# A change to a kernel

A Trainium2 kernel in raw Bass. Each change is traced through the code before it is run; then its result is given, and at the end why.

## The inputs

From the reference program:

~~~python
D_MODEL = 1024
BATCH = 1
SEQ = 256
DEPTH = 1
HEAD_DIM = 64
MOBA_HEADS = 8
SB_HEADS = 8
MOBA_WIDTH = MOBA_HEADS * HEAD_DIM
SB_WIDTH = SB_HEADS * HEAD_DIM
MOBA_BLOCK = 256
MOBA_TOPK = 3
MOBA_Q_CHUNK = 16
SB_Q_BLOCK = 128
MEM_TOKENS = 256
X_HEADS = 4
X_HEAD_DIM = 128
X_WIDTH = X_HEADS * X_HEAD_DIM
D_FF = 4 * D_MODEL
IN_COLS = 3 * MOBA_WIDTH + 3 * SB_WIDTH + 2 * D_MODEL
RMS_EPS = 1e-6
NEG = -1e30
kernel_name = "hybrid_moba_stickbreak_gated_block"
_drawn_inputs = setup_inputs
def setup_inputs(seed: int = 0) -> dict:
    key = jax.random.key(seed)
    ks = jax.random.split(key, 20)
    def w(k, shape, fan_in):
        return jax.random.normal(k, shape, jnp.float32) * (fan_in ** -0.5)
    def gain(k, shape):
        return 1.0 + 0.02 * jax.random.normal(k, shape, jnp.float32)
    L = DEPTH
    return {
        "x": jax.random.normal(ks[0], (BATCH, SEQ, D_MODEL), jnp.float32),
        "mem": jax.random.normal(ks[1], (BATCH, MEM_TOKENS, D_MODEL), jnp.float32),
        "g_mix": gain(ks[2], (L, D_MODEL)),
        "w_in": w(ks[3], (L, D_MODEL, IN_COLS), D_MODEL),
        "w_br_moba": w(ks[4], (L, MOBA_WIDTH, D_MODEL), MOBA_WIDTH),
        "w_br_sb": w(ks[5], (L, SB_WIDTH, D_MODEL), SB_WIDTH),
        "w_out": w(ks[6], (L, D_MODEL, D_MODEL), D_MODEL),
        "g_cross": gain(ks[7], (L, D_MODEL)),
        "g_mem": gain(ks[8], (L, D_MODEL)),
        "w_xq": w(ks[9], (L, D_MODEL, X_WIDTH), D_MODEL),
        "w_xkv": w(ks[10], (L, D_MODEL, 2 * X_WIDTH), D_MODEL),
        "w_xo": w(ks[11], (L, X_WIDTH, D_MODEL), X_WIDTH),
        "g_mlp": gain(ks[12], (L, D_MODEL)),
        "w_up": w(ks[13], (L, D_MODEL, D_FF), D_MODEL),
        "w_down": w(ks[14], (L, D_FF, D_MODEL), D_FF),
        "g_final": gain(ks[15], (D_MODEL,)),
    }
def setup_inputs(seed=0):
    import zlib
    import numpy as np
    out = dict(_drawn_inputs(seed))
    spreads = {}
    factors = {'g_mix': 5.273, 'g_cross': 8.0, 'g_mem': 8.0, 'g_mlp': 9.989, 'g_final': 8.056}
    for name, (base, spread) in spreads.items():
        noise = np.random.default_rng([zlib.crc32(name.encode()), seed]).standard_normal(out[name].shape)
        drawn = base * np.exp(spread * noise) if base else spread * noise
        out[name] = __import__('jax').numpy.asarray(drawn.astype(out[name].dtype))
    for name, factor in factors.items():
        out[name] = (out[name] * factor).astype(out[name].dtype)
    return out
~~~

## The kernel

This version passes the check below. Parts that the changes do not touch are left out, as marked.

~~~python
import concourse.bass as bass
from concourse import mybir
from contextlib import ExitStack
P = 128
def weight_chunks(width, xw, d, ff):
    qkv, at = 3 * width, {}
    cols = [("w_in", 0, 8, base + 256 * j, 256) for base in (0, qkv) for j in range(4)]
    cols += [("w_in", 4 * j, 4, base, 512) for base in (2 * width, qkv + 2 * width) for j in range(2)]
    at["gate"] = len(cols)
    cols += [("w_in", 0, 8, 2 * qkv + 256 * j, 256) for j in range(2 * d // 256)]
    mem_k = [("w_xkv", 0, 8, 256 * j, 256) for j in range(2)]
    mem_v = [("w_xkv", 4 * j, 4, xw, 512) for j in range(2)]
    at["mem_k0"] = len(cols)
    cols += [mem_k[0]]
    at["branch"] = len(cols)
    cols += [(w, 0, 4, 512 * n, 512) for n in range(2) for w in ("w_br_moba", "w_br_sb")]
    at["out"] = len(cols)
    cols += [("w_out", 2 * j, 2, 0, 1024) for j in range(4)]
    at["mem_k1"], at["mem_v0"], at["xq"], at["mem_v1"] = (len(cols) + j for j in (0, 1, 2, 4))
    cols += [mem_k[1], mem_v[0]] + [("w_xq", 0, 8, 256 * j, 256) for j in range(2)] + [mem_v[1]]
    at["xo"] = len(cols)
    cols += [("w_xo", 2 * j, 2, 0, 1024) for j in range(2)]
    at["up"] = len(cols)
    pairs = ff // 256
# ... lines 25 to 31 left out
def hybrid_layer(nc, x, front, mem, memT, g_final, weights, ff, out):
    fp32, f32r = mybir.dt.float32, mybir.dt.float32r
    ACT, ALU = mybir.ActivationFunctionType, mybir.AluOpType
    AX = mybir.AxisListType.X
    SEQ, D = x.shape[1], x.shape[2]
    TOK = SEQ // P
    KT = D // P
    HEADS, DH = 8, 64
    WIDTH = HEADS * DH
    XH, XDH = 4, 128
    XW = XH * XDH
    RING, RAW = 4, 6
    CH = 2048
    PAIRS = ff // (2 * P)
    EPS, NEG = 1e-6, -1e30
# ... lines 47 to 49 left out
    MK = [at_chunk["mem_k0"], at_chunk["mem_k1"]]
    MV = [at_chunk["mem_v0"], at_chunk["mem_v1"]]
    LAST = len(chunks) - 1
    BODY = 12
    PER = BODY // 2
    ITERS = (PAIRS - 4) // PER
# ... lines 56 to 58 left out
    def up_chunk(u):
        return UP0 + max(2 * u - 1, 0)
    def down_chunk(u):
        return min(UP0 + 2 * u + 2, LAST)
    A21, A11, A22, A12, S3, S1, S2, S4 = range(8)
    D1, D2 = S3, S1
    B11, B22, B21, B12 = range(4)
    T1, T3, T2, T4 = range(4)
    H = 512
    GAINS = 32
    FIRST, PAIR, HEAD_PIECES = 2, 2, KT + 1
    HALVES = [(c, k0, k0 + 4) for c in (2, 3) for k0 in (0, 4)]
    def first_half(c):
        return HEAD_PIECES + c - 2
    def piece_of(k):
        return k if k < FIRST else k + 1
    FRONT = [2 * SEQ + GAINS, 2 * SEQ, 2 * SEQ] + (KT - FIRST) * [3 * SEQ] + 4 * [CH // 2]
    def front_piece(j):
        begin = P * sum(FRONT[:j])
        return front[begin:begin + P * FRONT[j]].rearrange("(p n) -> p n", p=P)
    ctx = ExitStack()
    with ctx:
        at = [(nc.sbuf_base + 31) // 32 * 32]
        def place(name, shape, dt=fp32, over=None):
            size = 4
            for s in shape[1:]:
                size *= s
            offset = at[0] if over is None else over
            t = nc.alloc_sbuf_tensor_at(name, shape, dt, offset=offset)
            if over is None:
                at[0] += (size + 31) // 32 * 32
            return t, offset
        def sb(name, shape, dt=fp32, over=None):
            return place(name, shape, dt, over)[0]
        def skip_to(place_in_512):
            at[0] += (place_in_512 - at[0]) % 512
        def by_tokens(name, step, place_in_512):
            skip_to(place_in_512)
            return place(name, [P, KT, SEQ + step // 4], f32r)
        def sem(name):
            return ctx.enter_context(nc.semaphore(name))
# ... lines 100 to 102 left out
        res = sb("res", [P, TOK, D])
# ... lines 104 to 125 left out
        gfin = sb("gfin", [P, D], over=o)
        gateT, o = place("gateT", [P, 16, SEQ])
        xs = sb("xs", [P, TOK, D], over=o)
# ... lines 129 to 154 left out
        scratch = sb("scratch", [P, 4, 512], over=o + 8192)
        v_form = sb("v_form", [P, 512], over=o + 16384)
        w_form = sb("w_form", [P, 512], over=o + 18432)
        gains_room, o = place("gains_room", [P, GAINS])
        HEAD = KT * 3 * SEQ
        head_all = sb("head_all", [P, HEAD + GAINS], over=o - 4 * HEAD)
        gT = head_all[:, HEAD:HEAD + GAINS]
        def piece(j):
            ends = HEAD - 2 * SEQ * min(j, PAIR + 1) - 3 * SEQ * max(j - PAIR - 1, 0)
            return head_all[:, ends - (2 if j <= PAIR else 3) * SEQ:ends]
        def x_in_head(k):
            return piece(piece_of(k))[:, 0:SEQ]
        def w_in_head(k):
            return piece(piece_of(k))[:, SEQ:].rearrange("p (c n) -> p c n", n=SEQ)
        def w_tile(t, k):
            return t[:, 0:1 if k < FIRST else 2, k * SEQ:k * SEQ + SEQ]
# ... lines 171 to 180 left out
        neg_rstd = sb("neg_rstd", [P, 2])
        stat = sb("stat", [P, 5, 2])
        var = sb("var", [P, 5, 2])
        rstd = sb("rstd", [P, 5, 2])
# ... lines 185 to 188 left out
        x3_ms = sb("x3_ms", [P, TOK, 2])
# ... lines 190 to 195 left out
        X, MEM, X1, X2, X3 = range(5)
        G_MIX, G_CROSS, G_MEM, G_MLP = range(0, 32, 8)
        banks = ctx.enter_context(nc.psum_tensor("bank", [P, 8, 512], fp32))
        bank = [banks[:, i, :] for i in range(8)]
        MO_S, MO_PT, SB_Z, ATT_O = (2, 3), (6, 0), (4, 5), 7
        WARM_UP = 8
        V_BANKS, MV_BANKS, X_S, X_PT = ((0, 1), (6, 7)), (5, 2), (0, 1, 3, 6), (7, 4, 3, 6)
        X_ROW_BANK, MEM_ROW_BANK = 7, 7
        P3, P4, P5, P2, P1, P6, P7 = 1, 2, 3, 5, 4, 6, 7
        X3_BANKS = (P4, P5, P2, P3)
        def UP_BANK(u):
            return (6, 1)[u] if u < 2 else 0
        x_in = [sem(f"x_in{t}") for t in range(TOK)]
        raw_in = [sem(f"raw_in{s}") for s in range(RAW)]
        head_arrived = [sem(f"head_arrived{j}") for j in range(HEAD_PIECES - 2)] + [raw_in[1], raw_in[0]]
        half_in = [sem("half_of_chunk2_in"), raw_in[2], sem("half_of_chunk3_in"), raw_in[3]]
        piece_hi, piece_lo = sem("piece_hi"), sem("piece_lo")
        diag_ready, row_done, row_ready = sem("diag_ready"), sem("row_done"), sem("row_ready")
        memT_in, mem_in, gfin_in = sem("memT_in"), sem("mem_in"), sem("gfin_in")
        stored = sem("stored")
# ... lines 216 to 218 left out
        w_hi_ready, w_lo_ready, w_used = sem("w_hi_ready"), sem("w_lo_ready"), sem("w_used")
        half_ready, sumsq_act, sumsq_dve = sem("half_ready"), sem("sumsq_act"), sem("sumsq_dve")
        rstd_ready = sem("rstd_ready")
        NAMES = {X: "x", MEM: "mem", X1: "x1", X2: "x2"}
# ... lines 223 to 236 left out
        x_s, x_biased, x_exp, x_normed = sem("x_s"), sem("x_biased"), sem("x_exp"), sem("x_normed")
        x_t, x_pt, x_av, xo_hi, xo_lo = sem("x_t"), sem("x_pt"), sem("x_av"), sem("xo_hi"), sem("xo_lo")
        up_hi, up_lo, down_hi, down_lo = sem("up_hi"), sem("up_lo"), sem("down_hi"), sem("down_lo")
        t_made, t13_hi, t24_hi, t_lo_done = sem("t_made"), sem("t13_hi"), sem("t24_hi"), sem("t_lo_done")
        u_relu, u_sq, s_made, f_hi_done, f_lo_done = (sem(n) for n in ("u_relu", "u_sq", "s_made", "f_hi_done",
                                                                      "f_lo_done"))
        r2_ready, p1_scaled, p1_added = (sem(n) for n in ("r2_ready", "p1_scaled", "p1_added"))
        x2_sumsq, p_done, p1_out, v_made = sem("x2_sumsq"), sem("p_done"), sem("p1_out"), sem("v_made")
        tile_done, x3_ready, gained = sem("tile_done"), sem("x3_ready"), sem("gained")
        pool_gained = sem("pool_gained")
        fin, fin_act = sem("fin"), sem("fin_act")
        block = ctx.enter_context(nc.Block())
        @block.sync
        def _(sp):
            def load(c, slot, used=None):
                if used is not None:
                    sp.wait_ge(w_used, used)
                sp.dma_start(raw[:, slot, :], weights[bass.ds(c, 1), :, :].rearrange("c p n -> (c p) n"))\
                    .then_inc(raw_in[slot], 16)
            for j in range(HEAD_PIECES):
                dst = piece(j) if j else head_all[:, HEAD - 2 * SEQ:HEAD + GAINS]
                sp.dma_start(dst, front_piece(j)).then_inc(head_arrived[j], 16)
            for i, (c, k0, k1) in enumerate(HALVES):
                sp.dma_start(raw[:, c, k0 * SEQ:k1 * SEQ], front_piece(HEAD_PIECES + i)).then_inc(half_in[i], 16)
            for t in range(TOK):
                sp.dma_start(res[:, t, :], x[0, t * P:(t + 1) * P, :]).then_inc(x_in[t], 16)
            for c in range(4, LOOP0):
                load(c, c % RAW, c - RAW + 1 if c >= RAW else None)
                if c == 8:
                    sp.dma_start(mem_tok[:, :, :], mem[0, :, :].rearrange("(t p) d -> p t d", p=P)).then_inc(mem_in, 16)
                if c == 9:
                    sp.wait_ge(sumsq_act, 1)
                    sp.wait_ge(sumsq_dve, 1)
                    sp.dma_start(memT_raw[:, :, :], memT[:, :, :]).then_inc(memT_in, 16)
            with sp.Fori(0, ITERS) as i:
                for c in range(LOOP0, LOOP0 + BODY):
                    load(BODY * i + c, c % RAW, BODY * i + (c - RAW + 1))
            load(LAST, LAST % RAW, LAST - RAW + 1)
            sp.wait_ge(x_av, XH)
            sp.dma_start(gfin[:, :], g_final.rearrange("(a d) -> a d", a=1).to_broadcast([P, D])).then_inc(gfin_in, 16)
            sp.wait_ge(fin, 1)
            sp.dma_start(out[0, 0:P, 512:1024], xs[:, 0, 512:1024]).then_inc(stored, 16)
            sp.wait_ge(fin_act, 1)
            sp.dma_start(out[0, 0:P, 0:512], xs[:, 0, 0:512]).then_inc(stored, 16)
            sp.wait_ge(fin, 2)
            sp.wait_ge(fin_act, 2)
            sp.dma_start(out[0, P:2 * P, :], xs[:, 1, :]).then_inc(stored, 16)
            sp.wait_ge(stored, 16 * 3)
        @block.gpsimd
        def _(pool):
            steps = [0]
            def step(ins):
                steps[0] += 1
                ins.then_inc(pool_step, 1)
                pool.wait_ge(pool_step, steps[0])
            nc.gpsimd.memset(half[:, :], -0.5).then_inc(half_ready, 1)
            step(nc.gpsimd.memset(ident[:, :], 0.0))
            nc.gpsimd.affine_select(out=ident[:, :], in_=ident[:, :], compare_op=ALU.not_equal, fill=1.0, base=0,
                                    pattern=[[-1, P]], channel_multiplier=1).then_inc(ident_ready, 1)
            def rsqrt(n, t0=0, t1=TOK):
                step(nc.gpsimd.tensor_scalar(var[:, n, t0:t1], stat[:, n, t0:t1], 1.0 / D, EPS, ALU.mult, ALU.add))
                nc.gpsimd.tensor_tensor(rstd[:, n, t0:t1], var[:, n, t0:t1], half[:, t0:t1], ALU.pow)\
                    .then_inc(rstd_ready, 1)
            pool.wait_ge(half_ready, 1)
            pool.wait_ge(sumsq_act, 1)
            pool.wait_ge(sumsq_dve, 1)
            rsqrt(X)
            step(nc.gpsimd.memset(neg_ones, -1.0))
            nc.gpsimd.affine_select(out=neg_tri_r[:, :], in_=neg_ones, compare_op=ALU.is_ge, fill=0.0, base=0,
                                    pattern=[[-1, P]], channel_multiplier=1).then_inc(masks_ready, 1)
            step(nc.gpsimd.memset(future_r[:, :, :].bitcast(fp32), 0.0))
            step(nc.gpsimd.affine_select(out=future_r[:, :, :], in_=future_r[:, :, :].bitcast(fp32),
                                         compare_op=ALU.is_gt, fill=NEG, base=0, pattern=[[0, 2], [1, P]],
                                         channel_multiplier=-1))
            nc.gpsimd.tensor_copy(ident_r[:, :], ident[:, :]).then_inc(masks_ready, 1)
            step(nc.gpsimd.iota(alibi[:, 0, :], pattern=[[1, SEQ]], base=-P, channel_multiplier=-1,
                                allow_small_or_imprecise_dtypes=True))
            for h in range(HEADS - 1, -1, -1):
                step(nc.gpsimd.tensor_scalar(alibi[:, h, :], alibi[:, 0, :], 2.0 ** (-8.0 * (h + 1) / HEADS), 0.0,
                                             ALU.mult, ALU.add))
            for h in range(HEADS):
                last = nc.gpsimd.affine_select(out=alibi[:, h, :], in_=alibi[:, h, :], compare_op=ALU.is_ge, fill=NEG,
                                               base=P, pattern=[[-1, SEQ]], channel_multiplier=1)
                last.then_inc(alibi_ready, 1)
            pool.wait_ge(sumsq_dve, 2)
            rsqrt(MEM)
            pool.wait_ge(sumsq_dve, 3)
            rsqrt(X1)
            def x3_rstd(t):
                pool.wait_ge(sumsq_act, 2 * t + 3)
                step(nc.gpsimd.tensor_scalar(var[:, X3, t:t + 1], x3_ms[:, t, 1:2], x3_ms[:, t, 0:1], EPS, ALU.add,
                                             ALU.add))
                nc.gpsimd.tensor_tensor(rstd[:, X3, t:t + 1], var[:, X3, t:t + 1], half[:, 0:1], ALU.pow)\
                    .then_inc(rstd_ready, 1)
            pool.wait_ge(p1_scaled, 1)
            nc.gpsimd.tensor_tensor(res[:, 1, 0:512], res[:, 1, 0:512], relu[:, :], ALU.add).then_inc(p1_added, 1)
            pool.wait_ge(gfin_in, 16)
            pool.wait_ge(x3_ready, 1)
            nc.gpsimd.tensor_tensor(xs[:, 0, 0:512], res[:, 0, 0:512], gfin[:, 0:512], ALU.mult).then_inc(pool_gained, 1)
            x3_rstd(0)
            x3_rstd(1)
        T_AT = {X1: [(b, m) for b in (0, 1, 6, 7) for m in range(2)],
                X2: [(0, 0), (1, 0), (7, 0), (4, 0), (2, 0), (2, 1), (3, 0), (3, 1)]}
        def t_tile(n, k):
            b, m = T_AT[n][k]
            return bank[b][:, SEQ * m:SEQ * m + SEQ]
        def bank_full(n, k):
            return 1 + max(j for j in range(KT) if T_AT[n][j][0] == T_AT[n][k][0])
        def flat(t):
            return t.rearrange("p b t -> p (b t)")
        def sb_weights(p):
            return (sb_aT, sb_aT1, sb_aT, sb_t)[p]
        @block.scalar
        def _(act):
            copy = nc.scalar.activation
            nc.scalar.preload_act_table_set("natural_log_exp_and_others")
            def split_hi(slot, rslot, arrived, used):
                act.wait_ge(raw_in[rslot], arrived)
                if used is not None:
                    act.wait_ge(w_used, used)
                copy(w_hi[:, slot, :], raw[:, rslot, :], ACT.Copy).then_inc(w_hi_ready, 1)
            def split(c):
                split_hi(c % RING, c % RAW, 16 * (c // RAW + 1), c - RING + 1 if c >= RING else None)
            def high_T(n, k, dst, g):
                act.wait_ge(transposed[n], bank_full(n, k))
                copy(dst[:, k, :], t_tile(n, k), ACT.Copy, scale=gT[:, g + k:g + k + 1]).then_inc(hi_done[n], 1)
            def high_in(n, k, dst, whole, g):
                copy(dst[:, k, :], whole[:, k, :], ACT.Copy, scale=gT[:, g + k:g + k + 1])\
                    .then_inc(hi_done[n], 1)
            def head_high(k):
                act.wait_ge(head_arrived[piece_of(k)], 16)
                copy(hT_hi[:, k, :], x_in_head(k), ACT.Copy, scale=gT[:, G_MIX + k:G_MIX + k + 1])\
                    .then_inc(hi_done[X], 1)
                ready, n = (piece_hi, 1) if k < KT - 1 else (w_hi_ready, 2)
                copy(w_tile(w_hi, k), w_in_head(k), ACT.Copy).then_inc(ready, n)
            for k in range(FIRST):
                head_high(k)
            act.wait_ge(head_arrived[PAIR], 16)
            copy(w_hi[:, 1, 0:2 * SEQ], piece(PAIR), ACT.Copy).then_inc(piece_hi, 1)
            for k in range(FIRST, KT):
                head_high(k)
            for i, (c, k0, k1) in enumerate(HALVES):
                cols = slice(k0 * SEQ, k1 * SEQ)
                act.wait_ge(half_in[i], 16)
                copy(w_hi[:, c, cols], raw[:, c, cols], ACT.Copy).then_inc((piece_hi, w_hi_ready)[i % 2], 1)
            act.wait_ge(x_in[0], 16)
            copy(xs[:, 0, :], res[:, 0, :], ACT.Square, accum_out=stat[:, X, 0:1]).then_inc(sumsq_act, 1)
            for c in range(4, 12):
                split(c)
            act.wait_ge(rstd_ready, 1)
            def v_out(b):
                act.wait_ge(w_used, 10 + 2 * b)
                for t in range(TOK):
                    copy(v_tok[:, t, b * WIDTH:(b + 1) * WIDTH], bank[V_BANKS[b][t]][:, :], ACT.Copy,
                         scale=rstd[:, X, t:t + 1]).then_inc(v_evac, 1)
            def att_high(p):
                act.wait_ge(sb_av, p + 1)
                copy(aT_hi[:, p:p + 5:4, :], bank[ATT_O].rearrange("p (b q) -> p b q", b=2), ACT.Copy)\
                    .then_inc(att_hi, 1)
# ... lines 396 to 483 left out
            def arrived(c, i):
                act.wait_ge(raw_in[c % RAW], 16 * (BODY // RAW) * i + 16 * (c // RAW + 1))
            def high_up(u, i=0):
                c = up_chunk(u)
                arrived(c, i)
                act.wait_ge(w_used, BODY * i + (c - RING + 1))
                copy(w_hi[:, c % RING, :], raw[:, c % RAW, :], ACT.Copy).then_inc(up_hi, 1)
            def high_down(u, i=0, cols=3 * H):
                c = down_chunk(u)
                arrived(c, i)
                act.wait_ge(w_used, BODY * i + (c - RING + 1))
                copy(w_hi[:, c % RING, 0:cols], raw[:, c % RAW, 0:cols], ACT.Copy).then_inc(down_hi, 1)
            def high_t13(u, i=0):
                act.wait_ge(t_made, 3 * PER * i + (3 * u + 1))
                if u >= 2:
                    act.wait_ge(w_used, BODY * i + (down_chunk(u - 2) + 1))
                copy(t_hi[:, u % 2, 0:2 * H], t_sum[:, u % 2, 0:2 * H], ACT.Copy).then_inc(t13_hi, 1)
            def high_t24(u, i=0):
                act.wait_ge(t_made, 3 * PER * i + (3 * u + 3))
                copy(t_hi[:, u % 2, 2 * H:4 * H], t_sum[:, u % 2, 2 * H:4 * H], ACT.Copy).then_inc(t24_hi, 1)
            def square_relu(u, i=0):
                act.wait_ge(w_used, BODY * i + (up_chunk(u) + 1))
                copy(relu[:, :], bank[UP_BANK(u)][:, :], ACT.Relu).then_inc(u_relu, 1)
                if u >= 1:
                    act.wait_ge(f_lo_done, PER * i + u)
                act.wait_ge(u_relu, PER * i + (u + 1))
                copy(forms[:, 0:4 * P], relu[:, :], ACT.Square).then_inc(u_sq, 1)
            def high_forms(u, i=0, made=3, upto=8):
                act.wait_ge(s_made, 3 * PER * i + (3 * u + made))
                first = P if upto == 8 else 0
                copy(f_hi[:, u % 2, first:upto * P], forms[:, first:upto * P], ACT.Copy).then_inc(f_hi_done, 1)
            def mlp_step(u, i=0):
                if u > 1:
                    high_forms(u - 1, i)
                high_t13(u, i)
                high_down(u, i)
                square_relu(u, i)
                high_t24(u, i)
                high_up(u + 2, i)
# ... lines 523 to 544 left out
            act.wait_ge(x2_ready, TOK)
            for t in range(TOK):
                copy(xs[:, t, :], res[:, t, :], ACT.Square, accum_out=stat[:, X2, t:t + 1]).then_inc(x2_sumsq, 1)
            square_relu(u + 1)
            high_forms(u + 1, made=1, upto=6)
            act.wait_ge(p_done, 1)
            copy(p1_copy[:, :], bank[P1][:, :], ACT.Copy).then_inc(p1_out, 1)
            act.wait_ge(r2_ready, 1)
            copy(relu[:, :], bank[P1][:, :], ACT.Copy, scale=rstd[:, X2, 1:2]).then_inc(p1_scaled, 1)
            for t in range(TOK):
                for c in range(2):
                    act.wait_ge(x3_ready, 2 * t + c + 1)
                    copy(scratch[:, 2 * t + c, :], res[:, t, 512 * c:512 * c + 512], ACT.Square, scale=D ** -0.5,
                         accum_out=x3_ms[:, t, c:c + 1]).then_inc(sumsq_act, 1)
            act.wait_ge(pool_gained, 1)
            act.wait_ge(rstd_ready, 4)
            copy(xs[:, 0, 0:512], xs[:, 0, 0:512], ACT.Copy, scale=rstd[:, X3, 0:1]).then_inc(fin_act, 1)
            act.wait_ge(gained, 1)
            act.wait_ge(rstd_ready, 5)
            copy(xs[:, 1, 0:512], xs[:, 1, 0:512], ACT.Copy, scale=rstd[:, X3, 1:2]).then_inc(fin_act, 1)
        @block.vector
        def _(dve):
            steps = [0]
            def step(ins):
                steps[0] += 1
                ins.then_inc(dve_step, 1)
                dve.wait_ge(dve_step, steps[0])
            sub = ALU.subtract
            def low(dst, whole, high):
                return nc.vector.tensor_tensor(dst, whole, high.bitcast(fp32), sub)
            def split_lo(slot, rslot, hi):
                dve.wait_ge(w_hi_ready, hi)
                low(w_lo[:, rslot, :], raw[:, rslot, :], w_hi[:, slot, :]).then_inc(w_lo_ready, 1)
            def split(c):
                split_lo(c % RING, c % RAW, c + 1)
            def low_T(n, k, hi, lo, g):
                dve.wait_ge(hi_done[n], bank_full(n, k))
                nc.vector.scalar_tensor_tensor(lo[:, k, :], t_tile(n, k), gT[:, g + k:g + k + 1],
                                               hi[:, k, :].bitcast(fp32), ALU.mult, sub).then_inc(lo_done[n], 1)
            def sum_squares(scratch, src, n, t):
                return nc.vector.tensor_tensor_reduce(out=scratch, in0=src, in1=src, scale=1.0, scalar=0.0,
                                                      op0=ALU.mult, op1=ALU.add, accum_out=stat[:, n, t:t + 1])
            def low_in(n, k, hi, lo, whole, g):
                dve.wait_ge(hi_done[n], k + 1)
                nc.vector.scalar_tensor_tensor(lo[:, k, :], whole[:, k, :], gT[:, g + k:g + k + 1],
                                               hi[:, k, :].bitcast(fp32), ALU.mult, sub).then_inc(lo_done[n], 1)
            def head_low(k):
                dve.wait_ge(head_arrived[piece_of(k)], 16)
                dve.wait_ge(hi_done[X], k + 1)
                nc.vector.scalar_tensor_tensor(hT_lo[:, k, :], x_in_head(k), gT[:, G_MIX + k:G_MIX + k + 1],
                                               hT_hi[:, k, :].bitcast(fp32), ALU.mult, sub).then_inc(lo_done[X], 1)
                dve.wait_ge(*((piece_hi, piece_of(k) + 1) if k < KT - 1 else (w_hi_ready, 2)))
                ready, n = (piece_lo, 1) if k < KT - 1 else (w_lo_ready, 2)
                low(w_tile(w_lo, k), w_in_head(k), w_tile(w_hi, k)).then_inc(ready, n)
            def diagonal(n, rows):
                dve.wait_ge(rstd_ready, rows)
                for t in range(TOK):
                    last = nc.vector.tensor_scalar(rstd_diag[:, t * P:(t + 1) * P], ident[:, :], rstd[:, n, t:t + 1],
                                                   -1.0, ALU.mult, ALU.mult)
                last.then_inc(diag_ready, 1)
            def spread(dst, b, rows):
                dve.wait_ge(row_done, rows)
                nc.vector.tensor_copy(dst[:, :], bank[b][:, 0:SEQ]).then_inc(row_ready, 1)
            def halves_of(t):
                return t.rearrange("p (a n) -> p a n", a=2)
            def twice(row):
                return row.rearrange("p (a n) -> p a n", a=1).to_broadcast([P, 2, SEQ])
# ... lines 612 to 622 left out
            dve.wait_ge(x_in[1], 16)
            sum_squares(xs[:, 1, :], res[:, 1, :], X, 1).then_inc(sumsq_dve, 1)
            dve.wait_ge(ident_ready, 1)
            diagonal(X, 1)
# ... lines 627 to 639 left out
            def att_low(p):
                dve.wait_ge(att_hi, p + 1)
                low(aT_lo[:, p:p + 5:4, :], bank[ATT_O].rearrange("p (b q) -> p b q", b=2), aT_hi[:, p:p + 5:4, :])\
                    .then_inc(att_lo, 1)
# ... lines 644 to 676 left out
            def gate_out(h):
                dve.wait_ge(w_used, GATE0 + h + 1)
                nc.vector.tensor_tensor(gateT[:, 2 * h:2 * h + 2, :], halves_of(bank[h % 2][:, :]),
                                        twice(rstd_row[:, :]), ALU.mult).then_inc(gate_evac, 1)
# ... lines 681 to 705 left out
            def mem_k_out(i, b):
                dve.wait_ge(row_ready, 2)
                dve.wait_ge(w_used, MK[i] + 1)
                nc.vector.tensor_tensor(mkT[:, 2 * i:2 * i + 2, :], halves_of(bank[b][:, :]), twice(mem_row[:, :]),
                                        ALU.mult).then_inc(mk_evac, 1)
# ... lines 711 to 733 left out
            def wait_tile(t, c, n, used):
                i = 2 * t + c
                dve.wait_ge(*((tile_done, 3 * n + i + 1) if i < 3 else (w_used, used)))
            def add_residual(n, used, banks, done):
                for t in range(TOK):
                    for c in range(2):
                        wait_tile(t, c, n, used)
                        s = res[:, t, 512 * c:512 * c + 512]
                        last = nc.vector.tensor_tensor(s, bank[banks[2 * t + c]][:, :], s, ALU.add)
                    last.then_inc(done, 1)
# ... lines 744 to 771 left out
            def blocks(t, n):
                return t.rearrange("p (b n) -> p b n", n=n)
            def sum_t13(u, i=0):
                c = down_chunk(u)
                dve.wait_ge(raw_in[c % RAW], 16 * (BODY // RAW) * i + 16 * (c // RAW + 1))
                if u >= 2:
                    dve.wait_ge(w_used, BODY * i + (down_chunk(u - 2) + 1))
                b = raw[:, c % RAW, :]
                b12 = b[:, H * B12:H * B12 + H].rearrange("p (a n) -> p a n", a=1).to_broadcast([P, 2, H])
                nc.vector.tensor_tensor(blocks(t_sum[:, u % 2, 0:2 * H], H), blocks(b[:, 0:2 * H], H), b12, ALU.add)\
                    .then_inc(t_made, 1)
            def sum_t(u, t, b, t_in, made, i=0):
                c = down_chunk(u)
                dve.wait_ge(t_made, 3 * PER * i + made)
                nc.vector.tensor_tensor(t_sum[:, u % 2, H * t:H * t + H], raw[:, c % RAW, H * b:H * b + H],
                                        t_sum[:, u % 2, H * t_in:H * t_in + H], ALU.add).then_inc(t_made, 1)
            def sum_t2(u, i=0):
                sum_t(u, T2, B22, T1, 3 * u + 1, i)
            def sum_t4(u, i=0):
                sum_t(u, T4, B21, T2, 3 * u + 2, i)
# ... lines 792 to 804 left out
            def low_up(u, i=0):
                c = up_chunk(u)
                dve.wait_ge(up_hi, PER * i + (u + 1))
                low(w_lo[:, c % RAW, :], raw[:, c % RAW, :], w_hi[:, c % RING, :]).then_inc(up_lo, 1)
            def low_down(u, a, b, made, i=0):
                c = down_chunk(u)
                dve.wait_ge(down_hi, PER * i + (u + 1))
                dve.wait_ge(t_made, 3 * PER * i + made)
                cols = slice(H * a, H * b)
                low(w_lo[:, c % RAW, cols], raw[:, c % RAW, cols], w_hi[:, c % RING, cols]).then_inc(down_lo, 1)
            def low_t(u, i=0):
                dve.wait_ge(t13_hi, PER * i + (u + 1))
                dve.wait_ge(t24_hi, PER * i + (u + 1))
                low(t_lo[:, u % 2, :], t_sum[:, u % 2, :], t_hi[:, u % 2, :]).then_inc(t_lo_done, 1)
            def form(n, of):
                return forms[:, n * P:n * P + of * P]
            def form_s31(u, i=0):
                dve.wait_ge(u_sq, PER * i + (u + 1))
                a21 = form(A21, 1).rearrange("p (a n) -> p a n", a=1).to_broadcast([P, 2, P])
                nc.vector.tensor_tensor(blocks(form(S3, 2), P), a21, blocks(form(A11, 2), P), sub).then_inc(s_made, 1)
            def form_s2(u, i=0):
                dve.wait_ge(s_made, 3 * PER * i + (3 * u + 1))
                nc.vector.tensor_tensor(form(S2, 1), form(A11, 1), form(S1, 1), sub).then_inc(s_made, 1)
            def form_s4(u, i=0):
                dve.wait_ge(s_made, 3 * PER * i + (3 * u + 2))
                nc.vector.tensor_tensor(form(S4, 1), form(A12, 1), form(S2, 1), sub).then_inc(s_made, 1)
            def low_forms(u, i=0, upto=8):
                dve.wait_ge(f_hi_done, PER * i + (u + 1))
                cols = slice(P if upto == 8 else 0, upto * P)
                low(f_lo[:, u % 2, cols], forms[:, cols], f_hi[:, u % 2, cols]).then_inc(f_lo_done, 1)
            def mlp_step(u, i=0):
                sum_t13(u, i)
                low_forms(u - 1, i)
                sum_t2(u, i)
                mlp_rest(u, i)
            def mlp_rest(u, i=0):
                low_up(u + 1, i)
                sum_t4(u, i)
                form_s31(u, i)
                low_down(u, B11, B21 + 1, 3 * u + 3, i)
                form_s2(u, i)
                low_t(u, i)
                form_s4(u, i)
# ... lines 848 to 872 left out
            step(nc.vector.reciprocal(rstd[:, X2, :], var[:, X2, :]))
            nc.vector.tensor_scalar(neg_rstd[:, :], rstd[:, X2, :], -1.0, None, ALU.mult).then_inc(r2_ready, 1)
            dve.wait_ge(r2_ready, 1)
            dve.wait_ge(gfin_in, 16)
            dve.wait_ge(u_sq, u + 1)
            a = blocks(forms[:, :], P)
            nc.vector.tensor_tensor(a[:, D1:D2 + 1, :], a[:, A11:A12 + 1:2, :], a[:, A21:A22 + 1:2, :], sub)\
                .then_inc(s_made, 1)
            low_forms(u, upto=6)
            def add_p(t, c, src, scale):
                s = res[:, t, 512 * c:512 * c + 512]
                return nc.vector.scalar_tensor_tensor(s, src, scale[:, t:t + 1], s, ALU.mult, ALU.add)
            r2, n2 = rstd[:, X2, :], neg_rstd[:, :]
            dve.wait_ge(p1_out, 1)
            dve.wait_ge(p_done, 3)
            nc.vector.tensor_tensor(v_form[:, :], p1_copy[:, :], bank[P6][:, :], sub).then_inc(v_made, 1)
            dve.wait_ge(v_made, 1)
            nc.vector.tensor_tensor(w_form[:, :], v_form[:, :], bank[P7][:, :], sub).then_inc(v_made, 1)
            add_p(1, 1, v_form[:, :], n2).then_inc(v_made, 1)
            dve.wait_ge(v_made, 2)
            add_p(0, 0, w_form[:, :], r2)
            add_p(0, 1, w_form[:, :], n2).then_inc(v_made, 1)
            dve.wait_ge(v_made, 4)
            def x3(t, c):
                wait_tile(t, c, 2, LAST + 1)
                add_p(t, c, bank[X3_BANKS[2 * t + c]][:, :], r2).then_inc(x3_ready, 1)
            x3(0, 0)
            x3(0, 1)
            add_p(1, 1, bank[P5][:, :], r2).then_inc(v_made, 1)
            dve.wait_ge(p1_added, 1)
            x3(1, 0)
            dve.wait_ge(v_made, 5)
            x3(1, 1)
            def finish(t, c):
                cols = slice(512 * c, 512 * c + 512)
                dve.wait_ge(x3_ready, 2 * t + c + 1)
                dve.wait_ge(rstd_ready, 4 + t)
                nc.vector.scalar_tensor_tensor(xs[:, t, cols], res[:, t, cols], rstd[:, X3, t:t + 1], gfin[:, cols],
                                               ALU.mult, ALU.mult).then_inc(fin, 1)
            finish(0, 1)
            dve.wait_ge(x3_ready, 3)
            nc.vector.tensor_tensor(xs[:, 1, 0:512], res[:, 1, 0:512], gfin[:, 0:512], ALU.mult).then_inc(gained, 1)
            finish(1, 1)
        @block.tensor
        def _(pe):
            mm, tr = nc.tensor.matmul, nc.tensor.transpose
            def weights_T(c, xh, xl, k0, nk, outs, used, kt_wait=None, between=None, at_=(0, 1),
                          halved=None):
                cols = CH // nk
                if used is not None:
                    pe.wait_ge(w_lo_ready, used)
                order = [(k, m) for m in range(len(outs)) for k in range(nk)]
                if kt_wait:
                    order = [(k, m) for k in range(nk) for m in range(len(outs))]
                for k, m in order:
                    if kt_wait and m == 0:
                        kt_wait(k)
                    if between and (k, m) == at_:
                        between()
                    a = k * cols + m * P
                    wh, wl = w_hi[:, c % RING, a:a + P], w_lo[:, c % RAW, a:a + P]
                    first = k == 0 and (m == 0 or not kt_wait)
                    for n, (w, v) in enumerate(((wh, xh), (wh, xl), (wl, xh))):
                        for t in (range(TOK) if (k, m, n) == halved else (None,)):
                            tok = slice(0, SEQ) if t is None else slice(t * P, t * P + P)
                            last = mm(outs[m][:, tok], w, v[:, k0 + k, tok], start=first and n == 0 and not t,
                                      stop=k == nk - 1 and n == 2, skip_group_check=bool(kt_wait or halved))
                last.then_inc(w_used, 1)
            def weights_move(chunk, xh, xl, k0, nk, outs, used, start, stop, tiles=False, between=None,
                             end_halved=None):
                cols = CH // nk
                wh, wl = w_hi[:, chunk % RING, :], w_lo[:, chunk % RAW, :]
                pe.wait_ge(w_lo_ready, used)
                for t in range(TOK):
                    for cs in ([[0], [1]] if tiles else [range(cols // 512)]):
# ... lines 948 to 962 left out
                        if tiles and (t, cs) != (TOK - 1, [1]):
                            last.then_inc(tile_done, 1)
                last.then_inc(w_used, 1)
            def halves(b):
                return [bank[b][:, 0:SEQ], bank[b][:, SEQ:2 * SEQ]]
            def transpose_stream(n, src, ready):
                for t in range(TOK):
                    pe.wait_ge(ready, t + 1)
                    for k in range(KT):
                        last = tr(t_tile(n, k)[:, t * P:(t + 1) * P], src[:, t, k * P:(k + 1) * P], ident[:, :])
                        if t == TOK - 1:
                            last.then_inc(transposed[n], 1)
# ... lines 975 to 978 left out
                def products(wt, v, wait=None):
                    for c, k in tiles:
                        for m in range(2):
                            a = k * SEQ + m * P
                            i = mm(halves(c)[m], wt[:, c, a:a + P], v[:, k, :],
                                   start=k == 0 and m == 0 and wt is w_hi and v is hT_hi,
                                   stop=last and wt is w_lo, skip_group_check=True)
                        if last and wt is w_lo:
                            i.then_inc(w_used, 1)
# ... lines 988 to 1000 left out
            def halves_of_chunk(c):
                def wait(k):
                    if k % 4 == 0:
                        pe.wait_ge(*((piece_lo, first_half(c)), (w_lo_ready, c + 1))[k // 4])
                return wait
            def spread_rstd(b, n):
                pe.wait_ge(masks_ready, 1)
                pe.wait_ge(diag_ready, n)
                mm(bank[b][:, 0:SEQ], neg_ones, rstd_diag[:, :], start=True, stop=True).then_inc(row_done, 1)
# ... lines 1010 to 1050 left out
            def gate(h, m):
                c = GATE0 + h
                for kk in range(KT):
                    a = kk * 256 + m * P
                    wh, wl = w_hi[:, c % RING, a:a + P], w_lo[:, c % RAW, a:a + P]
                    for n, (w, v) in enumerate(((wh, hT_hi), (wh, hT_lo), (wl, hT_hi))):
                        last = mm(halves(h % 2)[m], w, v[:, kk, :], start=kk == 0 and n == 0,
                                  stop=kk == KT - 1 and n == 2)
                return last
            def attended(p):
                o = bank[ATT_O]
                for b, a_ in enumerate((mo_pT, sb_weights(p))):
                    if b == 1:
                        pe.wait_ge(sb_exp, p + 1)
                    for kt, (qa, qb, ka, kb) in enumerate(((0, 256, 0, 256), (128, 256, 256, 384))):
                        for i in range(2):
                            v0 = b * WIDTH + DH * (2 * p + i)
                            last = mm(o[DH * i:DH * i + DH, SEQ * b + qa:SEQ * b + qb], v_tok[:, kt, v0:v0 + DH],
                                      a_[:, i, ka:kb], start=b == 0 and kt == 0, stop=kt == 1, skip_group_check=True)
                last.then_inc(sb_av, 1)
            def attend(p):
                pe.wait_ge(mo_pt, p + 1)
                pe.wait_ge(*((att_lo, p) if p else (row_ready, 2)))
                attended(p)
# ... lines 1075 to 1140 left out
            def cross_scores(p):
                pe.wait_ge(xq_evac, p + 1)
                for h in (2 * p, 2 * p + 1):
                    for t in range(TOK):
                        last = mm(bank[X_S[h]][:, SEQ * t:SEQ * t + SEQ], xqT[:, h, t * P:(t + 1) * P], mkT[:, h, :],
                                  start=True, stop=True)
                    last.then_inc(x_s, 1)
# ... lines 1148 to 1171 left out
            def up(u, i=0):
                pe.wait_ge(up_lo, PER * i + (u + 1))
                if u >= 2:
                    pe.wait_ge(u_relu, PER * i + u)
                weights_T(up_chunk(u), hT_hi, hT_lo, 0, KT, halves(UP_BANK(u)), None)
            def up_first():
                c, outs = up_chunk(0), halves(UP_BANK(0))
                pe.wait_ge(up_lo, 1)
                for k in range(KT):
                    pe.wait_ge(hi_done[X2], k + 1)
                    for n, (w, v) in enumerate(((w_hi[:, c % RING, :], hT_hi), (w_lo[:, c % RAW, :], hT_hi),
                                                (w_hi[:, c % RING, :], hT_lo))):
                        if v is hT_lo:
                            pe.wait_ge(lo_done[X2], k + 1)
                        for m in range(2):
                            a = k * SEQ + m * P
                            for t in (range(TOK) if (k, m, n) == (1, 0, 0) else (None,)):
                                tok = slice(0, SEQ) if t is None else slice(t * P, t * P + P)
                                last = mm(outs[m][:, tok], w[:, a:a + P], v[:, k, tok], start=(k, m, n) == (0, 0, 0),
                                          stop=(k, n) == (KT - 1, 2), skip_group_check=True)
                last.then_inc(w_used, 1)
            def down(u, i=0, start=False):
                c, b = down_chunk(u), u % 2
                singles = (w_hi[:, c % RING, :], w_lo[:, c % RAW, :])
                sums = (t_hi[:, b, :], t_lo[:, b, :])
                pe.wait_ge(down_lo, PER * i + (u + 1))
                pe.wait_ge(f_hi_done, PER * i + (u + 1))
                for p, a, (wh, wl), n in ((P1, A11, singles, B11), (P6, S2, sums, T2), (P7, S3, sums, T3),
                                          (P2, A12, singles, B21), (P4, A22, sums, T4), (P5, S1, sums, T1),
                                          (P3, S4, singles, B22)):
                    if p == P3 and start:
                        pe.wait_ge(u_relu, 2)
                    sh, sl = f_hi[:, b, a * P:a * P + P], f_lo[:, b, a * P:a * P + P]
                    if p == P6:
                        pe.wait_ge(t_lo_done, PER * i + (u + 1))
                    for j, (s, w) in enumerate(((sh, wh), (sh, wl), (sl, wh))):
                        if (p, j) == (P1, 2):
                            pe.wait_ge(f_lo_done, PER * i + (u + 1))
                        for a, e in (((0, H),) if (p, j) != (P3, 2) else ((0, H // 2), (H // 2, H))):
                            last = mm(bank[p][:, a:e], s, w[:, n * H + a:n * H + e], start=start and j == 0,
                                      stop=u == PAIRS - 2 and p in (P1, P6, P7) and j == 2, skip_group_check=True)
                    if u == PAIRS - 2 and p in (P1, P6, P7):
                        last.then_inc(p_done, 1)
                last.then_inc(w_used, 1)
            def down_plain(u):
                c, b = down_chunk(u), u % 2
                wh, wl = w_hi[:, c % RING, :], w_lo[:, c % RAW, :]
                pe.wait_ge(down_lo, u + 2)
                pe.wait_ge(f_lo_done, u + 1)
                for p, pairs in ((P4, ((A21, B11), (A22, B21))), (P5, ((A21, B12), (A22, B22))),
                                 (P2, ((A11, B11), (A12, B21))), (P3, ((D1, B12), (D2, B22)))):
                    for k, (a, n) in enumerate(pairs):
                        sh, sl = f_hi[:, b, a * P:a * P + P], f_lo[:, b, a * P:a * P + P]
                        for j, (s, w) in enumerate(((sh, wh), (sh, wl), (sl, wh))):
                            last = mm(bank[p], s, w[:, n * H:n * H + H], start=False, stop=(k, j) == (1, 2),
                                      skip_group_check=True)
                    last.then_inc(w_used if p == P3 else tile_done, 1)
            up_first()
            up(1)
            down(0, start=True)
            with pe.Fori(0, ITERS) as i:
                for u in range(2, 2 + PER):
                    up(u, i)
                    down(u - 1, i)
            for u in (PAIRS - 2, PAIRS - 1):
                up(u)
                down(u - 1)
            down_plain(PAIRS - 1)
def kernel(**inputs):
# ... lines 1241 to 1243 left out
    def transposed(a):
        return a[0].T.reshape(-1, P, a.shape[1]).transpose(1, 0, 2)
# ... lines 1246 to 1262 left out
    for name, a in laid_out.items():
        a = np.ascontiguousarray(a)
        arrays[f"in_{name}_dram"] = a
        args.append(nc.dram_tensor(f"in_{name}_dram", a.shape, mybir.dt.from_np(a.dtype), kind="ExternalInput").ap())
    shape = inputs["x"].shape
    out = nc.dram_tensor("out_dram", shape, mybir.dt.float32, kind="ExternalOutput").ap()
# ... lines 1269 to 1271 left out
~~~

## The check

Each version is built for the chip and then run in the instruction-level simulator with its race detector on. The run must end, and the outputs must be finite and agree with the reference within bounds. A version can fail by a data race, a semaphore race, a deadlock, NaN or inf, wrong values, a read of memory that it has not written, or a refusal by the build. The simulator fills memory that was never written with NaN and refuses most reads of bytes that still belong to an earlier tile.

## Change 1, to the kernel above

~~~diff
--- before.py
+++ after.py
@@ -203,6 +203,7 @@
         X_ROW_BANK, MEM_ROW_BANK = 7, 7
         P3, P4, P5, P2, P1, P6, P7 = 1, 2, 3, 5, 4, 6, 7
         X3_BANKS = (P4, P5, P2, P3)
+        GFIN_BANKS = (0, P1)
         def UP_BANK(u):
             return (6, 1)[u] if u < 2 else 0
         x_in = [sem(f"x_in{t}") for t in range(TOK)]
@@ -243,7 +244,7 @@
         r2_ready, p1_scaled, p1_added = (sem(n) for n in ("r2_ready", "p1_scaled", "p1_added"))
         x2_sumsq, p_done, p1_out, v_made = sem("x2_sumsq"), sem("p_done"), sem("p1_out"), sem("v_made")
         tile_done, x3_ready, gained = sem("tile_done"), sem("x3_ready"), sem("gained")
-        pool_gained = sem("pool_gained")
+        pool_gained, gfin_moved, x3_var = sem("pool_gained"), sem("gfin_moved"), sem("x3_var")
         fin, fin_act = sem("fin"), sem("fin_act")
         block = ctx.enter_context(nc.Block())
         @block.sync
@@ -278,10 +279,12 @@
             sp.dma_start(out[0, 0:P, 512:1024], xs[:, 0, 512:1024]).then_inc(stored, 16)
             sp.wait_ge(fin_act, 1)
             sp.dma_start(out[0, 0:P, 0:512], xs[:, 0, 0:512]).then_inc(stored, 16)
-            sp.wait_ge(fin, 2)
-            sp.wait_ge(fin_act, 2)
-            sp.dma_start(out[0, P:2 * P, :], xs[:, 1, :]).then_inc(stored, 16)
-            sp.wait_ge(stored, 16 * 3)
+            for c in range(2):
+                cols = slice(512 * c, 512 * c + 512)
+                sp.wait_ge(fin, 2 + c)
+                sp.wait_ge(fin_act, 2 + c)
+                sp.dma_start(out[0, P:2 * P, cols], xs[:, 1, cols]).then_inc(stored, 16)
+            sp.wait_ge(stored, 16 * 4)
         @block.gpsimd
         def _(pool):
             steps = [0]
@@ -323,9 +326,7 @@
             pool.wait_ge(sumsq_dve, 3)
             rsqrt(X1)
             def x3_rstd(t):
-                pool.wait_ge(sumsq_act, 2 * t + 3)
-                step(nc.gpsimd.tensor_scalar(var[:, X3, t:t + 1], x3_ms[:, t, 1:2], x3_ms[:, t, 0:1], EPS, ALU.add,
-                                             ALU.add))
+                pool.wait_ge(x3_var, t + 1)
                 nc.gpsimd.tensor_tensor(rstd[:, X3, t:t + 1], var[:, X3, t:t + 1], half[:, 0:1], ALU.pow)\
                     .then_inc(rstd_ready, 1)
             pool.wait_ge(p1_scaled, 1)
@@ -333,6 +334,9 @@
             pool.wait_ge(gfin_in, 16)
             pool.wait_ge(x3_ready, 1)
             nc.gpsimd.tensor_tensor(xs[:, 0, 0:512], res[:, 0, 0:512], gfin[:, 0:512], ALU.mult).then_inc(pool_gained, 1)
+            pool.wait_ge(sumsq_act, 3)
+            nc.gpsimd.tensor_scalar(var[:, X3, 0:1], x3_ms[:, 0, 1:2], x3_ms[:, 0, 0:1], EPS, ALU.add, ALU.add)\
+                .then_inc(x3_var, 1)
             x3_rstd(0)
             x3_rstd(1)
         T_AT = {X1: [(b, m) for b in (0, 1, 6, 7) for m in range(2)],
@@ -551,9 +555,13 @@
             copy(p1_copy[:, :], bank[P1][:, :], ACT.Copy).then_inc(p1_out, 1)
             act.wait_ge(r2_ready, 1)
             copy(relu[:, :], bank[P1][:, :], ACT.Copy, scale=rstd[:, X2, 1:2]).then_inc(p1_scaled, 1)
+            act.wait_ge(p1_scaled, 1)
+            act.wait_ge(gfin_in, 16)
+            for c in range(2):
+                copy(bank[GFIN_BANKS[c]][:, :], gfin[:, 512 * c:512 * c + 512], ACT.Copy).then_inc(gfin_moved, 1)
             for t in range(TOK):
                 for c in range(2):
-                    act.wait_ge(x3_ready, 2 * t + c + 1)
+                    act.wait_ge(x3_ready, 2 * t + c + 1 + t * c)
                     copy(scratch[:, 2 * t + c, :], res[:, t, 512 * c:512 * c + 512], ACT.Square, scale=D ** -0.5,
                          accum_out=x3_ms[:, t, c:c + 1]).then_inc(sumsq_act, 1)
             act.wait_ge(pool_gained, 1)
@@ -561,7 +569,9 @@
             copy(xs[:, 0, 0:512], xs[:, 0, 0:512], ACT.Copy, scale=rstd[:, X3, 0:1]).then_inc(fin_act, 1)
             act.wait_ge(gained, 1)
             act.wait_ge(rstd_ready, 5)
-            copy(xs[:, 1, 0:512], xs[:, 1, 0:512], ACT.Copy, scale=rstd[:, X3, 1:2]).then_inc(fin_act, 1)
+            for c in range(2):
+                cols = slice(512 * c, 512 * c + 256)
+                copy(xs[:, 1, cols], xs[:, 1, cols], ACT.Copy, scale=rstd[:, X3, 1:2]).then_inc(fin_act, 1)
         @block.vector
         def _(dve):
             steps = [0]
@@ -902,17 +912,28 @@
             dve.wait_ge(p1_added, 1)
             x3(1, 0)
             dve.wait_ge(v_made, 5)
-            x3(1, 1)
-            def finish(t, c):
-                cols = slice(512 * c, 512 * c + 512)
-                dve.wait_ge(x3_ready, 2 * t + c + 1)
+            for i in range(2):
+                dve.wait_ge(*((tile_done, 10), (w_used, LAST + 1))[i])
+                s = res[:, 1, 512 + 256 * i:768 + 256 * i]
+                nc.vector.scalar_tensor_tensor(s, bank[P3][:, 256 * i:256 * i + 256], r2[:, 1:2], s, ALU.mult, ALU.add)\
+                    .then_inc(x3_ready, 1)
+            def finish(t, c, c0):
+                cols = slice(512 * c + c0, 512 * c + 512)
                 dve.wait_ge(rstd_ready, 4 + t)
-                nc.vector.scalar_tensor_tensor(xs[:, t, cols], res[:, t, cols], rstd[:, X3, t:t + 1], gfin[:, cols],
-                                               ALU.mult, ALU.mult).then_inc(fin, 1)
-            finish(0, 1)
-            dve.wait_ge(x3_ready, 3)
-            nc.vector.tensor_tensor(xs[:, 1, 0:512], res[:, 1, 0:512], gfin[:, 0:512], ALU.mult).then_inc(gained, 1)
-            finish(1, 1)
+                nc.vector.scalar_tensor_tensor(xs[:, t, cols], bank[GFIN_BANKS[c]][:, c0:512], rstd[:, X3, t:t + 1],
+                                               res[:, t, cols], ALU.mult, ALU.mult).then_inc(fin, 1)
+            dve.wait_ge(gfin_moved, 2)
+            dve.wait_ge(x3_ready, 2)
+            finish(0, 1, 0)
+            dve.wait_ge(sumsq_act, 5)
+            nc.vector.tensor_scalar(var[:, X3, 1:2], x3_ms[:, 1, 1:2], x3_ms[:, 1, 0:1], EPS, ALU.add, ALU.add)\
+                .then_inc(x3_var, 1)
+            dve.wait_ge(x3_ready, 5)
+            b0, b1 = GFIN_BANKS
+            nc.vector.tensor_tensor(blocks(xs[:, 1, :], 512)[:, :, 0:256], banks[:, b0:b1 + 1:b1 - b0, 0:256],
+                                    blocks(res[:, 1, :], 512)[:, :, 0:256], ALU.mult).then_inc(gained, 1)
+            finish(1, 0, 256)
+            finish(1, 1, 256)
         @block.tensor
         def _(pe):
             mm, tr = nc.tensor.matmul, nc.tensor.transpose
@@ -1218,14 +1239,16 @@
                 wh, wl = w_hi[:, c % RING, :], w_lo[:, c % RAW, :]
                 pe.wait_ge(down_lo, u + 2)
                 pe.wait_ge(f_lo_done, u + 1)
-                for p, pairs in ((P4, ((A21, B11), (A22, B21))), (P5, ((A21, B12), (A22, B22))),
-                                 (P2, ((A11, B11), (A12, B21))), (P3, ((D1, B12), (D2, B22)))):
+                for p, pairs, (a_, e_) in ((P4, ((A21, B11), (A22, B21)), (0, H)), (P5, ((A21, B12), (A22, B22)), (0, H)),
+                                           (P2, ((A11, B11), (A12, B21)), (0, H)),
+                                           (P3, ((D1, B12), (D2, B22)), (0, H // 2)),
+                                           (P3, ((D1, B12), (D2, B22)), (H // 2, H))):
                     for k, (a, n) in enumerate(pairs):
                         sh, sl = f_hi[:, b, a * P:a * P + P], f_lo[:, b, a * P:a * P + P]
                         for j, (s, w) in enumerate(((sh, wh), (sh, wl), (sl, wh))):
-                            last = mm(bank[p], s, w[:, n * H:n * H + H], start=False, stop=(k, j) == (1, 2),
-                                      skip_group_check=True)
-                    last.then_inc(w_used if p == P3 else tile_done, 1)
+                            last = mm(bank[p][:, a_:e_], s, w[:, n * H + a_:n * H + e_], start=False,
+                                      stop=(k, j) == (1, 2), skip_group_check=True)
+                    last.then_inc(w_used if a_ else tile_done, 1)
             up_first()
             up(1)
             down(0, start=True)
~~~

### Trace

1. The diff, in order.
- `GFIN_BANKS = (0, P1)`: with `P1 = 4` this names banks 0 and 4.
- New semaphores `gfin_moved` and `x3_var`.
- SP: the row-tile-1 store becomes two column halves; the final wait on `stored` becomes 64.
- Pool: `x3_rstd` loses its variance op; the tile-0 variance stays on Pool with an increment of `x3_var`.
- ACT: copies `gfin` into banks 0 and 4; the last square waits `x3_ready` 5; the final scaling covers two 256-column pieces.
- DVE: `x3(1, 1)` splits into two halves of bank `P3` (bank 1); the tile-1 variance moves here; `finish` reads `gfin` from PSUM; `gained` covers 2 x 256 columns.
- PE: `down_plain` does `P3` in two column halves, the first posting `tile_done`, the second `w_used`.

2. Are banks 0 and 4 free when ACT writes `gfin`? `UP_BANK(u)` is 0 for u >= 2, so the last user of bank 0 is `up(PAIRS - 1)`. ACT's `square_relu(u + 1)` waits for its `w_used`, reads the bank, and waits on `u_relu` before the Square. The new copies come later on ACT. Bank 4 last receives a matmul at u = PAIRS-2, since `down_plain` uses only P4, P5, P2 and P3 (banks 2, 3, 5, 1). ACT waits `p_done` 1, reads the bank twice, and then meets `act.wait_ge(p1_scaled, 1)`. The source is covered by `act.wait_ge(gfin_in, 16)`. No later printed matmul touches either bank, so the placement holds.

3. Are the new DVE operands legal? `finish` has `bank[GFIN_BANKS[c]]` as its one PSUM tensor input and `res` from SBUF; the pointer scalar `rstd` is not a tensor input. The `gained` product reads `banks[:, 0:5:4, 0:256]`, shape [128, 2, 256], again the only PSUM input, against `res` blocks of the same shape. The Trainium skill allows VectorE at most one tensor input from PSUM. ACT writes PSUM in fp32, which is allowed. `dve.wait_ge(gfin_moved, 2)` puts both ACT writes before these reads.

4. Can `x3_var` be met by the wrong increment? Pool posts one and DVE the other, and Pool waits for 1 and then 2. DVE's increment follows `finish(0, 1, 0)`, which waits `rstd_ready` 4. The Pool posts are X, MEM, X1, then X3 tile 0; X2 uses a DVE reciprocal. The fourth post therefore follows Pool's wait for `x3_var` 1, which only Pool's own increment could have met. This closes.

5. Counts. `sumsq_act` has 1 before the tail; the four squares bring it to 5. Pool waits 3 and DVE waits 5, as the old `2 * t + 3` did. `x3_ready`: (0,0), (0,1), (1,0) and two halves give 5; ACT waits 1, 2, 3 and 2+1+1+1 = 5. `fin`: `finish(0,1,0)`, `finish(1,0,256)`, `finish(1,1,256)` give 3. `fin_act`: 1, then two pieces, 3. SP waits 2/2 then 3/3, so columns 0:512 are complete at the first pair and 512:1024 at the second. Four stores give 64.

6. Could the new waits form a cycle? ACT's squares need `x3_ready` up to 5, posted by DVE before `finish(0,1,0)`. DVE then needs `gfin_moved`, which ACT posts before its squares, and `rstd_ready` 4, which needs Pool after `sumsq_act` 3. `sumsq_act` 5 needs only `x3_ready` 5. Pool's tile 1 needs DVE's `x3_var`; ACT needs `pool_gained`, then `gained`. Every chain ends, and no deadlock appears.

7. Are `xs` and `res` ordered? DVE writes `xs[:, 1, 0:256]` and `xs[:, 1, 512:768]`, posts `gained`, and ACT scales exactly those in place. DVE's finishes write 256:512 and 768:1024, which are disjoint. `dve.wait_ge(x3_ready, 5)` covers the `res` tile-1 writes; ACT's earlier squares into `xs` precede `gfin_moved`. These are ordered.

8. PE arithmetic for `P3`. Trip P4 posts `tile_done` 7, P5 posts 8, P2 posts 9 (six came from the two earlier residuals by `3 * n + i + 1`). P3 with (0, 256) runs six matmuls and posts 10 because `a_` is 0. P3 with (256, 512) runs six more and posts `w_used` = LAST + 1. Operand slices `n * H + a_ : n * H + e_` match the output columns, and `start=False` adds to the earlier partial sums. The values are right.

9. What orders DVE's read of the first half against PE's second half? For i = 0, DVE waits `tile_done` 10 and reads `bank[P3][:, 0:256]`. That post comes from PE's sixth matmul; PE's next instructions are `mm(bank[p][:, 256:512], ...)` on the same bank 1, all 128 partitions, with no intervening wait. DVE does not wait for `w_used` until i = 1. The columns are disjoint, so no byte is shared. The question is therefore the bank rule: the Trainium skill states that a TensorE write and a VectorE read in one bank x quadrant at the same time collide, even at disjoint columns, and asks for guarding by bank and not by address.

10. Does timing or another wait keep them apart? Before that read, DVE waits for `p1_added`, `tile_done` 9 and `v_made` 5. None concerns PE's second half or holds PE back. If DVE is on time, it starts right after post 10, while six 256-column matmuls into bank 1 remain. If DVE were late, PE might be finished, but no line requires it. The old code waited for `w_used` LAST + 1, after all of P3, so the split removed the separation. Elsewhere, `bank_full` makes ACT and DVE wait until every tile sharing a bank is transposed, so it guards by whole bank. The suspicion stands.

11. Weighing. Counts, aliases, values and operands hold. The exposed access is DVE's read of bank 1 columns 0:256 against PE's writes to columns 256:512, unordered and likely to overlap. The forecast is a PSUM bank conflict reported as a race; the remaining doubt is whether the detector judges by bank or by bytes.

Verdict before the run: it fails with a data race (chance of passing: 17 in 100).

### Result

The version failed with a data race.

~~~text
PsumBankConflict: PSUM bank conflict (core 0): DVE READ(bank) and the earlier PE WRITE(bank) both use PSUM bank 1, partitions 0-31, and nothing orders them: the earlier instruction is PE instruction #2773 and engine DVE is only synchronized with PE instructions through #2767.
Prior Instruction I-4387 :  PE Matmult out=[dt.float32@bank_set+768:[[4096, 128], [1, 256]]] in=[dt.float32r@w_hi_51_set+6912:[[8192, 128], [1, 256]], dt.float32r@f_lo_77_set+1664:[[2048, 128], [1, 128]]] start_tensor_calc=False stop_tensor_calc=True tile_size=(128, 128) tile_position=(0, 0)  update:S[w_used]++1
Current Instruction I-1770 : DVE TensorScalarPtr wait:S[tile_done]>=10 out=[dt.float32@res_52_set+1536:[[2048, 128], [1, 256]]] in=[dt.float32@bank_set+512:[[4096, 128], [1, 256]], dt.float32@rstd_110_set+7:[[10, 128], [1, 1]], dt.float32@res_52_set+1536:[[2048, 128], [1, 256]]] op0=AluOpType.mult reverse0=False op1=AluOpType.add reverse1=False apply_transpose=False is_tensor_scalar_addr=False is_scalar_tensor_tensor=True is_tensor_tensor_scan=False negate_second_output=False  update:S[x3_ready]++1
~~~

## Trying a fix

Step 9 found it: current I-1770, waiting `tile_done` 10, is DVE's first-half read; prior I-4387, PE's #2773 posting `w_used`, ends the second. DVE is ordered only through #2767. The second half needs another bank: `P6`, free at `v_made` 1, keeps the overlap.

~~~diff
--- before.py
+++ after.py
@@ -913,8 +913,9 @@
             x3(1, 0)
             dve.wait_ge(v_made, 5)
-            for i in range(2):
+            for i, (p, c0) in enumerate(((P3, 512), (P6, 768))):
                 dve.wait_ge(*((tile_done, 10), (w_used, LAST + 1))[i])
-                s = res[:, 1, 512 + 256 * i:768 + 256 * i]
-                nc.vector.scalar_tensor_tensor(s, bank[P3][:, 256 * i:256 * i + 256], r2[:, 1:2], s, ALU.mult, ALU.add)\
+                dve.wait_ge(x3_ready, 3 + i)
+                s = res[:, 1, c0:D]
+                nc.vector.scalar_tensor_tensor(s, bank[p][:, 0:D - c0], r2[:, 1:2], s, ALU.mult, ALU.add)\
                     .then_inc(x3_ready, 1)
             def finish(t, c, c0):
@@ -1231,5 +1232,6 @@
                         for a, e in (((0, H),) if (p, j) != (P3, 2) else ((0, H // 2), (H // 2, H))):
                             last = mm(bank[p][:, a:e], s, w[:, n * H + a:n * H + e], start=start and j == 0,
-                                      stop=u == PAIRS - 2 and p in (P1, P6, P7) and j == 2, skip_group_check=True)
+                                      stop=u == PAIRS - 2 and j == 2 and (p in (P1, P6, P7) or (p, a) == (P3, H // 2)),
+                                      skip_group_check=True)
                     if u == PAIRS - 2 and p in (P1, P6, P7):
                         last.then_inc(p_done, 1)
@@ -1243,10 +1245,12 @@
                                            (P2, ((A11, B11), (A12, B21)), (0, H)),
                                            (P3, ((D1, B12), (D2, B22)), (0, H // 2)),
-                                           (P3, ((D1, B12), (D2, B22)), (H // 2, H))):
+                                           (P6, ((D1, B12), (D2, B22)), (H // 2, H))):
+                    if p == P6:
+                        pe.wait_ge(v_made, 1)
                     for k, (a, n) in enumerate(pairs):
                         sh, sl = f_hi[:, b, a * P:a * P + P], f_lo[:, b, a * P:a * P + P]
                         for j, (s, w) in enumerate(((sh, wh), (sh, wl), (sl, wh))):
-                            last = mm(bank[p][:, a_:e_], s, w[:, n * H + a_:n * H + e_], start=False,
-                                      stop=(k, j) == (1, 2), skip_group_check=True)
+                            last = mm(bank[p][:, 0:e_ - a_], s, w[:, n * H + a_:n * H + e_],
+                                      start=p == P6 and (k, j) == (0, 0), stop=(k, j) == (1, 2), skip_group_check=True)
                     last.then_inc(w_used if a_ else tile_done, 1)
             up_first()
~~~

After `tile_done` 10 PE writes only bank 6, so DVE may read all of bank 1, including the earlier sums in columns 256:512. The remaining product starts afresh in bank 6 after `v_form` has read it, and is added after `w_used`. `x3_ready` 4 orders the two updates of `res`; its total stays 5. `v_made` 1 depends on no post of `down_plain`. Group bookkeeping and left-out lines are the remaining risks. Chance of passing: 84 in 100.

The patched version passed the check.

The run confirms the patch in the simulator; it was not run on a chip. It cures the fault and leaves PE's second half free to overlap DVE's first update. It gives up the disjoint column halves on DVE: both updates now write columns 768:1024 of `res`, so `x3_ready` 4 must order them. For i = 0 the `x3_ready` 3 wait orders only disjoint columns. The changed `stop` was not tested alone.

## Why change 1 failed

The deciding rule is on the Trainium skill's PSUM page: a PSUM access is guarded by bank × quadrant, not by address, so disjoint columns do not separate a VectorE read from a TensorE write. Before the change `x3(1, 1)` waited `w_used` at `LAST + 1`, after all of `P3`.

A chip could be harmed (not run): the page reports `PSUM_COLLISION` and wrong reads when such accesses overlap, even at disjoint columns.

The trace in hindsight. The forecast was right. Step 9 decided it, and step 10 correctly listed `p1_added`, `tile_done` 9 and `v_made` 5 as no protection. The result settles step 11's doubt: between two engines in PSUM the detector judges by bank × quadrant, not bytes. The patched version shows that the early read can stay once PE's remaining writes go to another bank. Step 8's six earlier `tile_done` posts rest partly on `weights_move`, partly left out; step 5's starting `sumsq_act` of 1 and step 2's `square_relu(u + 1)` also pass through omitted lines.

To carry over. When a PSUM result is split by columns so that a reader may start early, check whether another engine may still access other columns of that bank, in the same 32-partition quadrants, after the semaphore the reader waits on; disjoint columns do not separate the accesses.
